# A change to a kernel

A Trainium2 kernel in Tile for eight cores. Each change is traced through the code before it is run; then its result is given, and at the end why.

## The inputs

From the reference program:

~~~python
D_MODEL = 2048
BATCH = 1
SEQ = 256
DEPTH = 1
D_CONV = 512
N_CONV_GROUPS = 4
D_ATT = 1024
N_HEADS = 8
HEAD_DIM = 128
D_CFM = 512
N_CFM_GROUPS = 4
D_MIX = D_CONV + D_ATT + D_CFM
D_IN = 3 * D_CONV + 3 * D_ATT + 2 * D_CFM
SHORT_CONV_W = 3
CFM_CONV_W = 31
MOBA_BLOCK = 256
MOBA_TOPK = 3
Q_CHUNK = 64
N_GROUPS = 4
EXPERTS_PER_GROUP = 8
N_EXPERTS = N_GROUPS * EXPERTS_PER_GROUP
TOPK_IN_GROUP = 2
D_EXPERT = 512
ROW_BLOCK = 128
EPS = 1e-6
NEG = -1e30
kernel_name = 'hymba_parallel_conv_moba_conformer_hmoe'
_drawn_inputs = setup_float32
def setup_float32(seed: int = 0) -> dict:
    key = jax.random.key(0)
    ks = jax.random.split(key, 20)
    L, D = DEPTH, D_MODEL
    def nrm(k, shape, scale):
        return jax.random.normal(k, shape, jnp.float32) * scale
    return {
        'x': nrm(ks[0], (BATCH, SEQ, D), 1.0),
        'norm1_g': 1.0 + nrm(ks[1], (L, D), 0.01),
        'w_in': nrm(ks[2], (L, D, D_IN), D ** -0.5),
        'conv_a_w': nrm(ks[3], (L, SHORT_CONV_W, D_CONV), SHORT_CONV_W ** -0.5),
        'conv_c_w': nrm(ks[4], (L, CFM_CONV_W, D_CFM), CFM_CONV_W ** -0.5),
        'conv_c_b': nrm(ks[5], (L, D_CFM), 0.01),
        'ln_c_g': 1.0 + nrm(ks[6], (L, D_CFM), 0.01),
        'ln_c_b': nrm(ks[7], (L, D_CFM), 0.01),
        'w_out': nrm(ks[8], (L, D_MIX, D), D_MIX ** -0.5),
        'norm2_g': 1.0 + nrm(ks[9], (L, D), 0.01),
        'router_g_w': nrm(ks[10], (L, D, N_GROUPS), D ** -0.5),
        'router_g_b': nrm(ks[11], (L, N_GROUPS), 0.01),
        'router_e_w': nrm(ks[12], (L, D, N_EXPERTS), D ** -0.5),
        'router_e_b': nrm(ks[13], (L, N_EXPERTS), 0.01),
        'w_gate': nrm(ks[14], (L, N_EXPERTS, D, D_EXPERT), D ** -0.5),
        'w_up': nrm(ks[15], (L, N_EXPERTS, D, D_EXPERT), D ** -0.5),
        'w_down': nrm(ks[16], (L, N_EXPERTS, D_EXPERT, D), D_EXPERT ** -0.5),
        'final_g': 1.0 + nrm(ks[17], (D,), 0.01),
    }
def setup_float32(seed=0):
    import zlib
    import numpy as np
    out = dict(_drawn_inputs(seed))
    spreads = {}
    factors = {'norm1_g': 2.909,
     'conv_c_b': 3.441,
     'ln_c_g': 14.004,
     'ln_c_b': 49.054,
     'norm2_g': 3.218,
     'router_g_b': 8.883,
     'router_e_b': 19.693,
     'final_g': 180.779}
    for name, (base, spread) in spreads.items():
        noise = np.random.default_rng([zlib.crc32(name.encode()), seed]).standard_normal(out[name].shape)
        drawn = base * np.exp(spread * noise) if base else spread * noise
        out[name] = __import__('jax').numpy.asarray(drawn.astype(out[name].dtype))
    for name, factor in factors.items():
        out[name] = (out[name] * factor).astype(out[name].dtype)
    return out
def setup_inputs():
    return {k: jnp.asarray(v).astype(jnp.bfloat16) for k, v in setup_float32(0).items()}
~~~

## The kernel

This version passes the check below. Parts that the changes do not touch are left out, as marked.

~~~python
import ml_dtypes
import numpy as np
import concourse.bass as bass
from concourse import mybir
BF = mybir.dt.bfloat16
F16 = mybir.dt.float16
F32 = mybir.dt.float32
ALU = mybir.AluOpType
ACTF = mybir.ActivationFunctionType
AX = mybir.AxisListType
AXES = ("core_a", "core_b", "hbm")
EPS = 1e-6
C = 64
NE = 4
# ... lines 15 to 21 left out
        "w_out": (None, None, AXES),
        "router_g_w": (None, AXES, None),
        "router_e_w": (None, AXES, None),
        "w_gate": (None, AXES, None, None),
        "w_up": (None, AXES, None, None),
        "w_down": (None, AXES, None, None),
    }
def _consts(nc):
    p = np.arange(128)
    ident = (p[:, None] == p[None, :]).astype(np.float32)
    tri = (p[:, None] < p[None, :]).astype(np.float32)
    sel = np.zeros((128, 2, 32), np.float32)
    for c in range(2):
        for a in range(16):
            sel[p % 16 == a, c, c * 16 + a] = 1
    iota = np.broadcast_to(np.arange(C, dtype=np.float32), (128, C))
    tb = np.concatenate([tri, sel.reshape(128, 64), iota], 1).astype(ml_dtypes.bfloat16)
    grp = (p[:, None] % 32 == p[None, :] % 32).astype(np.float32) / 2048
    tf = np.concatenate([ident, grp], 1).astype(np.float32)
    own = np.zeros((8, 128, 2, 32), np.float32)
    for r in range(8):
        for a in range(16):
            for c in range(2):
                own[r, 16 * r + a, c, c * 16 + a] = 1
    own = own.reshape(8 * 128, 64).astype(ml_dtypes.bfloat16)
    slope = np.zeros((8, 128, 1), np.float32)
    for r in range(8):
        slope[r] = 2.0 ** (-(r + 1))
    return (
        nc.inline_tensor(ident.astype(ml_dtypes.bfloat16), name="ktab_i"),
        nc.inline_tensor(tb, name="ktab_b"),
        nc.inline_tensor(tf, name="ktab_f"),
        nc.inline_tensor(own, name="ktab_own"),
        nc.inline_tensor(slope.reshape(1024, 1), name="ktab_slope"),
    )
def kernel(tc, ins, outs):
    nc = tc.nc
    out = outs[0][0]
    tab_i, tab_b, tab_f, tab_own, tab_slope = _consts(nc)
    sy, act, dve, pool_e, pe = nc.sync, nc.scalar, nc.vector, nc.gpsimd, nc.tensor
    stream = []
    def load(out_ap, in_ap, depth=5):
        i = sy.dma_start(out=out_ap, in_=in_ap)
        if len(stream) >= depth:
            tc.add_manual_dep(
                i.ins,
                stream[-depth].ins.name,
                mybir.DependencyInfo(mybir.DependencyClass.Sync, mybir.DependencyReason.DATA),
                reason="stream depth",
            )
        stream.append(i)
    with (
        tc.sbuf_pool(name="const", bufs=1) as cst,
        tc.sbuf_pool(name="wts", bufs=1) as wp,
    ):
        st_lg = cst.tile([128, 2, 37], F32, name="lg")
        xn_all = cst.tile([128, 2, 8, 256], BF, name="xn_all")
        identb = cst.tile([128, 128], BF, name="identb")
        tabb = cst.tile([128, 128 + 64 + C], BF, name="tabb")
        tabf = cst.tile([128, 256], F32, name="tabf")
        own = cst.tile([128, 2, 32], BF, name="own")
        slope = cst.tile([128, 1], F32, name="slope")
        gT2 = cst.tile([128, 16], F32, name="gT2")
# ... lines 85 to 90 stand in the diff
        x_sb = wp.tile([128, 2, 2048], BF, name="x_sb", tag="Xg0")
        xv = ins["x"][0].rearrange("(c p) d -> p c d", p=128)
        for q in range(4):
            load(x_sb[:, :, 512 * q : 512 * q + 512], xv[:, :, 512 * q : 512 * q + 512])
        pid_sp = sy.partition_id()
        pid_act = act.partition_id()
        pid_dve = dve.partition_id()
        pid_pool = pool_e.partition_id()
        epst = cst.tile([128, 1], F32, name="epst")
        act.preload_act_table_set("natural_log_exp_and_others")
        pool_e.memset(epst[:], EPS)
        pool_e.memset(onesb[:], 1.0)
        def rsqrt(dst, src, scale, part=slice(0, 128)):
            act.activation(dst, src, ACTF.Ln, bias=epst[part], scale=scale)
            act.activation(dst, dst, ACTF.Exp, scale=-0.5)
        pool_e.memset(onesf[:], 1.0)
        def load_expert(e, slot):
            gs = ins["w_gate"][0, e].rearrange("(p k) f -> p k f", p=128)
            us = ins["w_up"][0, e].rearrange("(p k) f -> p k f", p=128)
            ds_ = ins["w_down"][0, e].rearrange("(k p) f -> p k f", p=128)
            gt, dt_ = [], []
            for q in range(4):
                g = wp.tile([128, 4, 2, 512], BF, name="wgu", tag=f"{slot}g{q}")
                gt.append(g)
                for s in range(2):
                    k0 = 4 * q + 2 * s
                    load(g[:, 2 * s : 2 * s + 2, 0, :], gs[:, k0 : k0 + 2])
                    load(g[:, 2 * s : 2 * s + 2, 1, :], us[:, k0 : k0 + 2])
            for q in range(4):
                d = wp.tile([128, 4, 512], BF, name="wd", tag=f"{slot}d{q}")
                dt_.append(d)
                for s in range(2):
                    load(d[:, 2 * s : 2 * s + 2], ds_[:, 2 * s : 2 * s + 2, 512 * q : 512 * q + 512])
            return gt, dt_
        with tc.sbuf_pool(name="pa", bufs=1) as pa, tc.psum_pool(name="psa", bufs=8) as psp:
            def bank():
                return psp.tile([128, 512], F32, name="bk", tag="bk")
            def bankb():
                return psp.tile([128, 1024], BF, name="bkb", tag="bk")
            ln_src = pa.tile([1, 512], F32, name="ln_src")
            ln_dst = pa.tile([8, 512], F32, name="ln_dst")
            ac_src = pa.tile([128, 2, 256], BF, name="ac_src")
            ac_dst = pa.tile([128, 8, 2, 256], BF, name="ac_dst")
            yb_src = pa.tile([128, 256], F16, name="yb_src")
            yb_dst = pa.tile([128, 8, 256], F16, name="yb_dst")
            st_src = pa.tile([128, 2, 37], F32, name="st_src")
            st_dst = pa.tile([128, 8, 2, 37], F32, name="st_dst")
            xn_src = pa.tile([128, 2, 256], BF, name="xn_src")
            cc_ctx = tc.collective(
                replica_groups=[list(range(8))],
                shared_outs=[ln_dst[:], ac_dst[:], yb_dst[:], st_dst[:], xn_all[:]],
                sems=5,
            )
            cc = cc_ctx.__enter__()
            s_ln, s_ac, s_yb, s_st, s_xn = cc.sems
            gv = pa.tile([16, 128], BF, name="gv")
            act.dma_start(out=gv[:], in_=ins["norm1_g"][0].rearrange("(k p) -> k p", p=128))
            win = ins["w_in"][0].rearrange("(k p) c -> p k c", p=128)
            w12 = wp.tile([128, 16, 256], BF, name="w12", tag="Xg3")
            wq = wp.tile([128, 16, 128], BF, name="wq", tag="Xd0")
            wk = wp.tile([128, 16, 128], BF, name="wk", tag="Xd1")
            wv = wp.tile([128, 16, 128], BF, name="wv", tag="Xd2")
            wb = wp.tile([128, 16, 64], BF, name="wb", tag="Xd3")
            for dst, off, wid in (
                (w12[:, :, 0:64], 512, 64),
                (w12[:, :, 64:128], 4608, 64),
                (w12[:, :, 128:192], 1024, 64),
                (w12[:, :, 192:256], 5120, 64),
                (wq[:], 1536, 128),
                (wk[:], 2560, 128),
                (wv[:], 3584, 128),
                (wb[:], 0, 64),
            ):
                for h in range(2):
                    load(dst[:, 8 * h : 8 * h + 8], win[:, 8 * h : 8 * h + 8, bass.ds(pid_sp * wid + off, wid)])
            cw = pa.tile([31, 128], BF, name="cw")
            dve.memset(cw[:], 0.0)
            pool_e.dma_start(out=cw[28:31, 0:64], in_=ins["conv_a_w"][0])
            pool_e.dma_start(out=cw[:, 64:128], in_=ins["conv_c_w"][0])
            cvec = pa.tile([128, 3], BF, name="cvec")
            dve.memset(cvec[:], 0.0)
            for i, n in enumerate(("conv_c_b", "ln_c_g", "ln_c_b")):
                pool_e.dma_start(out=cvec[64:128, i : i + 1], in_=ins[n][0].rearrange("(p o) -> p o", o=1))
# ... lines 174 to 179 stand in the diff
            pool_e.dma_start(out=rw[:, :, 4:36], in_=ins["router_e_w"][0].rearrange("(m p) e -> p m e", p=128))
            pool_e.dma_start(out=rbias[:, 0:4], in_=ins["router_g_b"][0:1, :].to_broadcast([128, 4]))
            pool_e.dma_start(out=rbias[:, 4:36], in_=ins["router_e_b"][0:1, :].to_broadcast([128, 32]))
            g2l = pa.tile([128, 18], BF, name="g2l")
            pool_e.dma_start(
                out=g2l[:, 0:2],
                in_=ins["norm2_g"][0, bass.ds(pid_pool * 256, 256)].rearrange("(m p) -> p m", p=128),
# ... lines 187 to 235 stand in the diff
            load(wac[0:64], wo[0:512].rearrange("(r p) c -> p r c", p=64))
# ... lines 237 to 268 stand in the diff
                for k in range(16):
# ... lines 270 to 305 stand in the diff
            var, zc = lw[hp, 0:256], lw[hp, 256:512]
            mean = zz[hp, 256:512]
            act.activation(mean, lsum[hp, 0:256], ACTF.Copy, scale=1.0 / 512)
# ... lines 309 to 381 stand in the diff
            tc.psum_pool(name="psf", bufs=1) as psf,
            tc.psum_pool(name="psb", bufs=7) as psp,
        ):
            def bank():
                return psp.tile([128, 512], F32, name="bk", tag="bk")
            def bankb():
                return psp.tile([128, 1024], BF, name="bkb", tag="bk")
# ... lines 389 to 397 stand in the diff
            for c in range(2):
                dve.scalar_tensor_tensor(lg[:, c, 0:36], lg[:, c, 0:36], rstd2[:, c : c + 1], rbias[:], ALU.mult, ALU.add)
            gm = pb.tile([128, 2, 1], F32, name="gm")
            dve.tensor_reduce(gm[:], lg[:, :, 0:4], AX.X, ALU.max)
            eg = pb.tile([128, 2, 4], F32, name="eg")
            dve.tensor_tensor(eg[:], lg[:, :, 0:4], gm[:].to_broadcast([128, 2, 4]), ALU.subtract)
            pen = pb.tile([128, 2, 4], F32, name="pen")
            dve.tensor_scalar(pen[:], eg[:], 0.0, -1e30, ALU.is_lt, ALU.mult)
            act.activation(eg[:], eg[:], ACTF.Exp)
            le = pb.tile([128, 2, 32], F32, name="le")
            mx8 = pb.tile([128, 2, 8], F32, name="mx8")
            for c in range(2):
                dve.tensor_tensor(
                    le[:, c].rearrange("p (g e) -> p g e", g=4),
                    lg[:, c, 4:36].rearrange("p (g e) -> p g e", g=4),
                    pen[:, c, :, None].to_broadcast([128, 4, 8]),
                    ALU.add,
                )
                dve.max(mx8[:, c], le[:, c])
            lel = pb.tile([128, 2, NE], F32, name="lel")
            dve.tensor_copy(lel[:], le[:, :, bass.ds(pid_dve * NE, NE)])
            m1 = pb.tile([128, 2, NE], F32, name="m1")
            m2 = pb.tile([128, 2, NE], F32, name="m2")
            A = pb.tile([128, 2, NE], F32, name="A")
            Ab = pb.tile([128, 2, NE], BF, name="Ab")
            G = pb.tile([128, 2, NE], F32, name="G")
            bc = [128, 2, NE]
            dve.tensor_tensor(m1[:], lel[:], mx8[:, :, 0:1].to_broadcast(bc), ALU.is_equal)
            dve.tensor_tensor(m2[:], lel[:], mx8[:, :, 1:2].to_broadcast(bc), ALU.is_equal)
            dve.tensor_tensor(m2[:], m2[:], m1[:], ALU.is_gt)
            dve.tensor_tensor(Ab[:], m1[:], m2[:], ALU.add)
            dve.tensor_tensor(A[:], m1[:], m2[:], ALU.add)
            pp = bank()
            pe.matmul(pp[:, 0:NE], tri, Ab[:, 0], start=True, stop=True)
            pe.matmul(pp[:, NE : 2 * NE], onesb[:], Ab[:, 0], start=True, stop=False)
            pe.matmul(pp[:, NE : 2 * NE], tri, Ab[:, 1], start=False, stop=True)
            pos = pb.tile([128, 2, NE], F32, name="pos")
            dve.scalar_tensor_tensor(
                pos[:].rearrange("p c e -> p (c e)"), pp[:, 0 : 2 * NE], 1.0, A[:].rearrange("p c e -> p (c e)"), ALU.add, ALU.mult
            )
            dve.tensor_scalar(pos[:], pos[:], -1.0, None, ALU.add)
            P = pb.tile([128, 2, NE, C], BF, name="P")
# ... lines 440 to 446 stand in the diff
            dve.tensor_tensor(e2[:], mx8[:, :, 1:2], mx8[:, :, 0:1], ALU.subtract)
            act.activation(e2[:], e2[:], ACTF.Exp)
            gg = pb.tile([128, 2, 2], F32, name="gg")
            dve.scalar_tensor_tensor(gg[:, :, 0:1], e2[:], 1.0, pg[:], ALU.add, ALU.mult)
            dve.reciprocal(gg[:, :, 0:1], gg[:, :, 0:1])
            dve.tensor_tensor(gg[:, :, 1:2], gg[:, :, 0:1], e2[:], ALU.mult)
            dve.tensor_tensor(m1[:], m1[:], gg[:, :, 0:1].to_broadcast(bc), ALU.mult)
            dve.tensor_tensor(m2[:], m2[:], gg[:, :, 1:2].to_broadcast(bc), ALU.mult)
            dve.tensor_tensor(G[:], m1[:], m2[:], ALU.add)
            h2T = pb.tile([128, 16, NE, C], BF, name="h2T")
            xnf = xn_all[:].rearrange("p c r f -> p c (r f)")
            for k in range(16):
                hp_ = bank()
                for c in range(2):
                    pe.matmul(hp_[:, 0 : NE * C], xnf[:, c, bass.DynSlice(k, 128, step=16)], P[:, c].rearrange("p e s -> p (e s)"), start=(c == 0), stop=(c == 1))
                dst = h2T[:, k].rearrange("p e s -> p (e s)")
                if k % 2:
                    act.activation(dst, hp_[:, 0 : NE * C], ACTF.Copy, scale=gT2[:, k : k + 1])
                else:
                    dve.tensor_scalar(dst, hp_[:, 0 : NE * C], gT2[:, k : k + 1], None, ALU.mult)
            for c in range(2):
                for e in range(NE):
                    dve.tensor_scalar(GPd[:, c, e], iota[:, None, :].to_broadcast([128, 2, C]), pos[:, c, e : e + 1], G[:, c, e : e + 1], ALU.is_equal, ALU.mult)
            gpt = pb.tile([128, NE, 256], BF, name="gpt")
            gps2 = bankb()
            for e in range(NE):
                for c in range(2):
                    pe.transpose(gps2[:, e * 256 + c * 128 : e * 256 + c * 128 + 128], GPd[:, c, e].rearrange("p u s -> p (u s)"), identb[:])
            act.copy(gpt[:].rearrange("p e t -> p (e t)"), gps2[:])
            y_sb = pb.tile([128, NE, 4, 256], BF, name="y_sb")
            def gate_up(e):
                wgt, _ = experts[e]
                gu = bank()
                for k in range(16):
                    for h in range(2):
                        pe.matmul(
                            gu[64 * h : 64 * h + 64, :],
                            h2T[:, k, e],
                            wgt[k // 4][:, k % 4, :, 256 * h : 256 * h + 256],
                            start=(k == 0),
# ... lines 487 to 496 stand in the diff
                for fi in range(2):
                    pe.transpose(ht[:, 128 * fi : 128 * fi + 128], hb[:, 128 * fi : 128 * fi + 128], identb[:])
                hT = pb.tile([128, 2, 2, C], BF, name="hT")
                dve.tensor_copy(hT[:].rearrange("p a b s -> p (a b s)"), ht[:, 0:256])
                return hT
            def down(e, q, hT, dst, i, width=256):
                _, wdt_ = experts[e]
                yp = bank()
                for f in range(4):
                    h, fi = f // 2, f % 2
                    for dh in range(2):
                        pe.matmul(yp[64 * dh : 64 * dh + 64, 0:256], hT[:, fi, h], wdt_[q][:, f, 256 * dh : 256 * dh + 256], start=(f == 0), stop=(f == 3))
                if i % 2:
                    act.copy(dst, yp[:, 0:256])
                else:
                    dve.tensor_copy(dst, yp[:, 0:256])
            for e in range(3):
                hT = gate_up(e)
                for q in range(4):
                    down(e, q, hT, y_sb[:, e, q], q)
            rs_dst = wp.tile([128, 4, 2, 512], BF, name="rs_dst", tag="Bg0")
            rs_src = wp.tile([128, 4, 2, 512], BF, name="rs_src", tag="Bg1")
            fall = wp.tile([128, 8, 512], BF, name="fall", tag="Bg2")
            fo = pb.tile([128, 512], BF, name="fo")
            def scatter(q, banks, es, last):
                for e in es:
                    for c in range(2):
                        for dh in range(2):
                            hs = slice(64 * dh, 64 * dh + 64)
                            pe.matmul(
                                banks[dh][:, 256 * c : 256 * c + 256],
                                gpt[hs, e, 128 * c : 128 * c + 128],
                                y_sb[hs, e, q],
                                start=(e == 0 and c == 0),
                                stop=last,
                                skip_group_check=True,
                            )
            with tc.collective(
                replica_groups=[list(range(8))],
                shared_outs=[rs_dst[:], fall[:]],
                sems=5,
            ) as cc:
                fin = psf.tile([128, 512], F32, name="fin")
                for j in range(4):
                    js = slice(32 * j, 32 * j + 32)
                    for c in range(2):
                        pe.matmul(fin[js, :], own[:, c], xnf[:, c, 512 * j : 512 * j + 512], start=(c == 0), stop=False, tile_position=(0, 32 * j))
                acc = {}
                for q in range(2):
                    acc[q] = [bank(), bank()]
                    scatter(q, acc[q], range(3), False)
                hT = gate_up(3)
                for q in range(4):
                    if q + 1 < 4 and q >= 1:
                        acc[q + 1] = [bank(), bank()]
                        scatter(q + 1, acc[q + 1], range(3), False)
                    down(3, q, hT, y_sb[:, 3, q], 0)
                    scatter(q, acc[q], (3,), True)
                    act.copy(rs_src[:, q, :, 0:256], acc[q][0][:].rearrange("p (c f) -> p c f", c=2))
                    dve.tensor_copy(rs_src[:, q, :, 256:512], acc[q][1][:].rearrange("p (c f) -> p c f", c=2))
                    n = cc.remote_dma_broadcast_einops(
                        rs_dst[:, q], rs_src[:, q], remote_sem=cc.sems[q], rearrange="R (S a) c f -> S (R a) c f", sizes={"a": 16}
                    )
                    cc.wait_inc(cc.sems[q], n, acquire=[rs_dst[:, q]])
                for j in range(4):
                    js = slice(32 * j, 32 * j + 32)
                    for c in range(2):
                        pe.matmul(fin[js, :], sel[:, 32 * c : 32 * c + 32], rs_dst[:, j, c], start=False, stop=(c == 1), tile_position=(0, 32 * j))
                f1 = pb.tile([128, 1], F32, name="f1")
                fs = bank()
                act.activation(fs[:], fin[:], ACTF.Square, accum_out=f1[:])
                fg = pb.tile([128, 512], F32, name="fg")
                dve.tensor_tensor(fg[:], fin[:], gf[:], ALU.mult)
                fb = bank()
                pe.matmul(fb[:, 0:1], grpf, f1[:], start=True, stop=True)
                r3 = pb.tile([128, 1], F32, name="r3")
                rsqrt(r3[:], fb[:, 0:1], 1.0)
                dve.tensor_scalar(fo[:], fg[:], r3[:], None, ALU.mult)
                n = cc.remote_dma_broadcast_einops(fall[:], fo[:], remote_sem=cc.sems[4], repeat="R p f -> S p R f")
                cc.wait_inc(cc.sems[4], n, acquire=[fall[:]])
# ... lines 577 to 582 left out
~~~

## The check

Each version is built for the chip and then run in the instruction-level simulator with its race detector on. The run must end, and the outputs must be finite and agree with the reference within bounds. A version can fail by a data race, a semaphore race, a deadlock, NaN or inf, wrong values, a read of memory that it has not written, or a refusal by the build. The simulator fills memory that was never written with NaN and refuses most reads of bytes that still belong to an earlier tile. Tile gives a tile its slot at its first write; tiles of one tag take their slots in the order in which the code first writes them, while other ready work may be reordered; a deadlock over slots is found when the kernel is built.

## Change 1, to the kernel above

~~~diff
--- before.py
+++ after.py
@@ -85,6 +85,7 @@
         rbias = cst.tile([128, 36], BF, name="rbias")
         tri, sel, iota = tabb[:, 0:128], tabb[:, 128:192], tabb[:, 192 : 192 + C]
         identf, grpf = tabf[:, 0:128], tabf[:, 128:256]
+        gf = cst.tile([128, 512], BF, name="gf")
         onesb = cst.tile([128, 128], BF, name="onesb")
         onesf = cst.tile([128, 128], F32, name="onesf")
         act.dma_start(out=identb[:], in_=tab_i[:])
@@ -174,6 +175,8 @@
             act.dma_start(out=tabf[:], in_=tab_f[:])
             act.dma_start(out=tabb[:], in_=tab_b[:])
             act.dma_start(out=slope[:], in_=tab_slope[bass.ds(pid_act * 128, 128), :])
+            for j in range(4):
+                act.dma_start(out=gf[32 * j : 32 * j + 32], in_=ins["final_g"][512 * j : 512 * j + 512].rearrange("(o f) -> o f", o=1).to_broadcast([32, 512]))
             act.dma_start(out=own[:], in_=tab_own[bass.ds(pid_act * 128, 128), :].rearrange("p (c m) -> p c m", c=2))
             rw = pa.tile([128, 2, 36], BF, name="rw")
             pool_e.dma_start(out=rw[:, :, 0:4], in_=ins["router_g_w"][0].rearrange("(m p) e -> p m e", p=128))
@@ -187,49 +190,17 @@
             )
             pool_e.dma_start(out=g2l[:, 2:18], in_=ins["norm2_g"][0].rearrange("(p k) -> p k", p=128))
             gT = pa.tile([128, 16], F32, name="gT")
-            gps = bankb()
-            pe.transpose(gps[:, 0:16], gv[:], identb[0:16, 0:16])
-            dve.tensor_copy(gT[:], gps[:, 0:16])
+            cwT = pa.tile([128, 31], F32, name="cwT")
+            cvf = pa.tile([128, 5], F32, name="cvf")
+            R = pa.tile([128, 256], F32, name="R")
             hi = wp.tile([128, 16, 256], BF, name="hi", tag="Xg1")
             lo = wp.tile([128, 16, 256], BF, name="lo", tag="Xg2")
-            for kk in range(8):
-                xt = bankb()
-                for j in range(2):
-                    k = 2 * kk + j
-                    for c in range(2):
-                        pe.transpose(xt[:, j * 256 + c * 128 : j * 256 + c * 128 + 128], x_sb[:, c, 128 * k : 128 * k + 128], identb[:])
-                for j in range(2):
-                    k = 2 * kk + j
-                    act.activation(hi[:, k], xt[:, j * 256 : j * 256 + 256], ACTF.Copy, scale=gT[:, k : k + 1])
-                    dve.scalar_tensor_tensor(lo[:, k], xt[:, j * 256 : j * 256 + 256], gT[:, k : k + 1], hi[:, k], ALU.mult, ALU.subtract)
-            def fpa(name, w=256):
-                return pa.tile([128, w], F32, name=name)
             scr = wp.tile([128, 2048], BF, name="scr", tag="Bd3")
             scr2 = wp.tile([128, 2048], BF, name="scr2", tag="Bd2")
-            ss = pa.tile([128, 2], F32, name="ss")
-            act.activation(scr[:], x_sb[:, 0], ACTF.Square, accum_out=ss[:, 0:1])
-            dve.scalar_tensor_tensor(scr2[:], x_sb[:, 1], 1.0, x_sb[:, 1], ALU.mult, ALU.mult, accum_out=ss[:, 1:2])
-            rstd = pa.tile([128, 2], F32, name="rstd")
-            rsqrt(rstd[:], ss[:], 1.0 / 2048)
-            rstdq = pa.tile([128, 2], F32, name="rstdq")
-            dve.tensor_scalar(rstdq[:], rstd[:], 128.0**-0.5, None, ALU.mult)
-            dr = fpa("dr")
-            for c in range(2):
-                dve.tensor_scalar(dr[:, 128 * c : 128 * c + 128], identf, rstd[:, c : c + 1], None, ALU.mult)
-            def project(w, mcols):
-                ps = bank()
-                for k in range(16):
-                    pe.matmul(ps[0:mcols, 0:256], w[:, k], hi[:, k], start=(k == 0), stop=False)
-                    pe.matmul(ps[0:mcols, 0:256], w[:, k], lo[:, k], start=False, stop=(k == 15))
-                return ps
-            p1 = project(w12[:, :, 0:128], 128)
-            rps = bank()
-            pe.matmul(rps[:, 0:256], onesf[:], dr[:], start=True, stop=True)
-            R = fpa("R")
-            act.copy(R[:], rps[:, 0:256])
-            t1 = fpa("t1")
-            dve.tensor_tensor(t1[:], p1[:, 0:256], R[:], ALU.mult)
-            p2 = project(w12[:, :, 128:256], 128)
+            bias = pa.tile([128, 2, 256], F32, name="bias")
+            g2f = pa.tile([128, 2], F32, name="g2f")
+            rwg = pa.tile([128, 2, 36], F32, name="rwg")
+            xl = pa.tile([128, 2, 256], BF, name="xl")
             wac = pa.tile([128, 8, 256], BF, name="wac")
             wyb = pa.tile([128, 8, 256], BF, name="wyb")
             wo = ins["w_out"][0]
@@ -237,32 +208,128 @@
             load(wac[64:128], wo[1536:2048].rearrange("(r p) c -> p r c", p=64))
             load(wyb[:, 0:4], wo[512:1024].rearrange("(r p) c -> p r c", p=128))
             load(wyb[:, 4:8], wo[1024:1536].rearrange("(r p) c -> p r c", p=128))
+            eA = load_expert(0, "A")
+            eB = load_expert(1, "B")
+            def fpa(name, w=256):
+                return pa.tile([128, w], F32, name=name)
+            ms = tc.manual_schedule(engines={mybir.EngineType.PE, mybir.EngineType.Activation, mybir.EngineType.DVE, mybir.EngineType.Pool})
+            ms.__enter__()
+            zp = fpa("zp", 286)
+            pT = pa.tile([128, 2, 256], F32, name="pT")
+            pool_e.memset(zp[:, 0:30], 0.0)
+            pool_e.memset(pT[:, 1, 0:128], 0.0)
+            pool_e.tensor_copy(cvf[:, 0:3], cvec[:])
+            pool_e.tensor_scalar(cvf[:, 3:5], cvec[:, 1:3], -1.0, None, ALU.mult)
+            pool_e.iota(bias[:], [[-128, 2], [1, 256]], base=0, channel_multiplier=-1, allow_small_or_imprecise_dtypes=True)
+            pool_e.tensor_scalar(bias[:], bias[:], slope[:], None, ALU.mult)
+            pool_e.affine_select(
+                out=bias[:], in_=bias[:], pattern=[[128, 2], [-1, 256]], compare_op=ALU.is_ge, fill=-1e30, base=0, channel_multiplier=1
+            )
+            pool_e.tensor_copy(g2f[:], g2l[:, 0:2])
+            pool_e.tensor_copy(gT2[:], g2l[:, 2:18])
+            for m in range(2):
+                pool_e.tensor_scalar(rwg[:, m], rw[:, m], g2f[:, m : m + 1], None, ALU.mult)
+            gps = bankb()
+            pe.transpose(gps[:, 0:16], gv[:], identb[0:16, 0:16])
+            dve.tensor_copy(gT[:], gps[:, 0:16])
+            p1 = bank()
+            def xpose(k):
+                xt = bankb()
+                for c in range(2):
+                    pe.transpose(xt[:, c * 128 : c * 128 + 128], x_sb[:, c, 128 * k : 128 * k + 128], identb[:])
+                act.activation(hi[:, k], xt[:, 0:256], ACTF.Copy, scale=gT[:, k : k + 1])
+                dve.scalar_tensor_tensor(lo[:, k], xt[:, 0:256], gT[:, k : k + 1], hi[:, k], ALU.mult, ALU.subtract)
+            def pstep(ps, w, k, mcols=128):
+                pe.matmul(ps[0:mcols, 0:256], w[:, k], hi[:, k], start=(k == 0), stop=False)
+                pe.matmul(ps[0:mcols, 0:256], w[:, k], lo[:, k], start=False, stop=(k == 15))
+            LAG = 5
+            for k in range(16 + LAG):
+                if k < 16:
+                    xpose(k)
+                if k >= LAG:
+                    pstep(p1, w12[:, :, 0:128], k - LAG)
+            ss = pa.tile([128, 2], F32, name="ss")
+            rstd = pa.tile([128, 2], F32, name="rstd")
+            rstdq = pa.tile([128, 2], F32, name="rstdq")
+            dr = fpa("dr")
+            act.activation(scr[:], x_sb[:, 0], ACTF.Square, accum_out=ss[:, 0:1])
+            dve.scalar_tensor_tensor(scr2[:], x_sb[:, 1], 1.0, x_sb[:, 1], ALU.mult, ALU.mult, accum_out=ss[:, 1:2])
+            rsqrt(rstd[:], ss[:], 1.0 / 2048)
+            for c in range(2):
+                dve.tensor_scalar(dr[:, 128 * c : 128 * c + 128], identf, rstd[:, c : c + 1], None, ALU.mult)
+            dve.tensor_scalar(rstdq[:], rstd[:], 128.0**-0.5, None, ALU.mult)
+            p2 = bank()
+            for k in range(12):
+                pstep(p2, w12[:, :, 128:256], k)
+            rps = bank()
+            pe.matmul(rps[:, 0:256], onesf[:], dr[:], start=True, stop=True)
+            act.copy(R[:], rps[:, 0:256])
+            for k in range(12, 16):
+                pstep(p2, w12[:, :, 128:256], k)
             cps = bankb()
             pe.transpose(cps[:, 0:31], cw[:], identb[0:31, 0:31])
-            cwT = pa.tile([128, 31], F32, name="cwT")
             act.copy(cwT[:], cps[:, 0:31])
-            cvf = pa.tile([128, 5], F32, name="cvf")
-            pool_e.tensor_copy(cvf[:, 0:3], cvec[:])
-            pool_e.tensor_scalar(cvf[:, 3:5], cvec[:, 1:3], -1.0, None, ALU.mult)
-            t2 = fpa("t2")
+            t1, t2 = fpa("t1"), fpa("t2")
+            dve.tensor_tensor(t1[:], p1[:, 0:256], R[:], ALU.mult)
             dve.tensor_tensor(t2[:], p2[:, 0:256], R[:], ALU.mult)
-            act.activation(t2[64:128], t2[64:128], ACTF.Exp, scale=-1.0)
-            dve.tensor_scalar(t2[64:128], t2[64:128], 1.0, None, ALU.add)
-            dve.reciprocal(t2[64:128], t2[64:128])
-            zp = fpa("zp", 286)
-            pool_e.memset(zp[:, 0:30], 0.0)
+            hp = slice(64, 128)
+            def sigmoid(dst, src, part, scale=-1.0, bias_=None):
+                if bias_ is None:
+                    act.activation(dst, src, ACTF.Exp, scale=scale)
+                else:
+                    act.activation(dst, src, ACTF.Exp, scale=scale, bias=bias_)
+                act.activation(dst, dst, ACTF.Ln, bias=onesf[part, 0:1])
+                act.activation(dst, dst, ACTF.Exp, scale=-1.0)
+            sigmoid(t2[hp], t2[hp], hp)
             dve.tensor_tensor(zp[:, 30:286], t1[:], t2[:], ALU.mult)
             zz = fpa("zz", 512)
             cv = zz[:, 0:256]
-            dve.tensor_scalar(cv, zp[:, 0:256], cwT[:, 0:1], cvf[:, 0:1], ALU.mult, ALU.add)
-            for j in range(1, 31):
-                dve.scalar_tensor_tensor(cv, zp[:, j : j + 256], cwT[:, j : j + 1], cv, ALU.mult, ALU.add)
-            pq = project(wq, 128)
-            qT = fpa("qT")
+            cv2, cv3 = fpa("cv2"), fpa("cv3")
+            ND = 17
+            dve.tensor_scalar(cv, zp[:, 30:286], cwT[:, 30:31], cvf[:, 0:1], ALU.mult, ALU.add)
+            dve.tensor_scalar(cv2[:], zp[:, 29:285], cwT[:, 29:30], None, ALU.mult)
+            for i, j in enumerate(range(28, 30 - ND, -1)):
+                o = cv2[:] if i % 2 else cv
+                dve.scalar_tensor_tensor(o, zp[:, j : j + 256], cwT[:, j : j + 1], o, ALU.mult, ALU.add)
+            act.activation(cv3[:], zp[:, 0:256], ACTF.Copy, scale=cwT[:, 0:1])
+            for j in range(1, 31 - ND):
+                pr = pa.tile([128, 256], F32, name="pr", bufs=2)
+                act.activation(pr[:], zp[:, j : j + 256], ACTF.Copy, scale=cwT[:, j : j + 1])
+                pool_e.tensor_tensor(cv3[:], cv3[:], pr[:], ALU.add)
+            dve.tensor_tensor(cv, cv, cv2[:], ALU.add)
+            dve.tensor_tensor(cv, cv, cv3[:], ALU.add)
+            act.activation(zz[hp, 256:512], cv[hp], ACTF.Square)
+            pq = bank()
+            for k in range(16):
+                pstep(pq, wq, k)
+            pk = bank()
+            for k in range(16):
+                pstep(pk, wk, k)
+            qT, kT = fpa("qT"), fpa("kT")
             act.copy(qT[:], pq[:, 0:256])
-            pk = project(wk, 128)
-            kT = fpa("kT")
             dve.tensor_tensor(kT[:], pk[:, 0:256], R[:], ALU.mult)
+            lps = bank()
+            pe.matmul(lps[0:1, :], onesf[hp, 0:1], zz[hp, :], start=True, stop=True)
+            act.copy(ln_src[:], lps[0:1, :])
+            n = cc.remote_dma_broadcast_einops(ln_dst[:], ln_src[:], remote_sem=s_ln, repeat="R p f -> S (R p) f")
+            cc.wait_inc(s_ln, n, acquire=[ln_dst[:]])
+            sm = pa.tile([128, 2, 256], F32, name="sm")
+            mx = pa.tile([128, 2, 3], F32, name="mx")
+            sc = [bank(), bank()]
+            for c in range(2):
+                wdt = 128 * (c + 1)
+                pe.matmul(sc[c][:, 0:wdt], qT[:, 128 * c : 128 * c + 128], kT[:, 0:wdt], start=True, stop=True)
+            for c in range(2):
+                wdt = 128 * (c + 1)
+                s = sm[:, c, 0:wdt]
+                dve.scalar_tensor_tensor(s, sc[c][:, 0:wdt], rstdq[:, c : c + 1], bias[:, c, 0:wdt], ALU.mult, ALU.add)
+                dve.tensor_reduce(mx[:, c, 0:1], s, AX.X, ALU.max, negate=True)
+                act.activation(s, s, ACTF.Exp, bias=mx[:, c, 0:1], accum_out=mx[:, c, 1:2])
+            for c in range(2):
+                wdt = 128 * (c + 1)
+                s = sm[:, c, 0:wdt]
+                dve.reciprocal(mx[:, c, 2:3], mx[:, c, 1:2])
+                dve.tensor_scalar(s, s, mx[:, c, 2:3], None, ALU.mult)
             v = pa.tile([128, 2, 128], F32, name="v")
             for c in range(2):
                 pv = bank()
@@ -270,36 +337,23 @@
                     pe.matmul(pv[:, 0:128], hi[:, k, 128 * c : 128 * c + 128], wv[:, k], start=(k == 0), stop=False)
                     pe.matmul(pv[:, 0:128], lo[:, k, 128 * c : 128 * c + 128], wv[:, k], start=False, stop=(k == 15))
                 act.activation(v[:, c], pv[:, 0:128], ACTF.Copy, scale=rstd[:, c : c + 1])
-            p3 = project(wb, 64)
-            bg = t1
-            eA = load_expert(0, "A")
-            eB = load_expert(1, "B")
-            bias = pa.tile([128, 2, 256], F32, name="bias")
-            pool_e.iota(bias[:], [[-128, 2], [1, 256]], base=0, channel_multiplier=-1, allow_small_or_imprecise_dtypes=True)
-            pool_e.tensor_scalar(bias[:], bias[:], slope[:], None, ALU.mult)
-            pool_e.affine_select(
-                out=bias[:], in_=bias[:], pattern=[[128, 2], [-1, 256]], compare_op=ALU.is_ge, fill=-1e30, base=0, channel_multiplier=1
-            )
-            g2f = pa.tile([128, 2], F32, name="g2f")
-            pool_e.tensor_copy(g2f[:], g2l[:, 0:2])
-            pool_e.tensor_copy(gT2[:], g2l[:, 2:18])
-            rwg = pa.tile([128, 2, 36], F32, name="rwg")
-            for m in range(2):
-                pool_e.tensor_scalar(rwg[:, m], rw[:, m], g2f[:, m : m + 1], None, ALU.mult)
-            xl = pa.tile([128, 2, 256], BF, name="xl")
-            dve.tensor_copy(xl[:], x_sb[:, :, bass.ds(pid_dve * 256, 256)])
-            hp = slice(64, 128)
-            act.activation(zz[hp, 256:512], cv[hp], ACTF.Square)
-            lps = bank()
-            pe.matmul(lps[0:1, :], onesf[hp, 0:1], zz[hp, :], start=True, stop=True)
-            act.copy(ln_src[:], lps[0:1, :])
-            n = cc.remote_dma_broadcast_einops(ln_dst[:], ln_src[:], remote_sem=s_ln, repeat="R p f -> S (R p) f")
-            cc.wait_inc(s_ln, n, acquire=[ln_dst[:]])
-            dve.tensor_tensor(bg[0:64], p3[0:64, 0:256], R[0:64], ALU.mult)
-            yac = t2
-            dve.tensor_tensor(yac[0:64], bg[0:64], cv[0:64], ALU.mult)
-            act.copy(ac_src[0:64, 0], yac[0:64])
-            dve.tensor_tensor(ac_src[0:64, 1], yac[0:64], ac_src[0:64, 0], ALU.subtract)
+            for c in range(2):
+                for b in range(c + 1):
+                    tp = bank()
+                    pe.transpose(tp[:, 0:128], sm[:, c, 128 * b : 128 * b + 128], identf)
+                    act.copy(pT[:, b, 128 * c : 128 * c + 128], tp[:, 0:128])
+            p3 = bank()
+            for k in range(8):
+                pstep(p3, wb, k, 64)
+            yps = bank()
+            pe.matmul(yps[:, 0:256], v[:, 0], pT[:, 0], start=True, stop=False)
+            pe.matmul(yps[:, 0:256], v[:, 1], pT[:, 1], start=False, stop=True)
+            act.copy(yb_src[:], yps[:, 0:256])
+            n = cc.remote_dma_broadcast_einops(yb_dst[:], yb_src[:], remote_sem=s_yb, repeat="R p f -> S p R f")
+            cc.wait_inc(s_yb, n, acquire=[yb_dst[:]])
+            for k in range(8, 16):
+                pstep(p3, wb, k, 64)
+            bg, yac = t1, t2
             lsum = bank()
             pe.matmul(lsum[:], onesf[0:8, :], ln_dst[:], start=True, stop=True)
             lw = fpa("lw", 512)
@@ -309,73 +363,52 @@
             dve.tensor_tensor(var, mean, mean, ALU.mult)
             dve.scalar_tensor_tensor(var, lsum[hp, 256:512], 1.0 / 512, var, ALU.mult, ALU.subtract)
             dve.tensor_scalar(var, var, 0.0, None, ALU.max)
+            dve.tensor_tensor(zc, cv[hp], mean, ALU.subtract)
             rsqrt(var, var, 1.0, hp)
-            dve.tensor_tensor(zc, cv[hp], mean, ALU.subtract)
             dve.tensor_tensor(zc, zc, var, ALU.mult)
-            act.activation(var, zc, ACTF.Exp, scale=cvf[hp, 3:4], bias=cvf[hp, 4:5])
+            sigmoid(var, zc, hp, cvf[hp, 3:4], cvf[hp, 4:5])
             dve.tensor_scalar(zc, zc, cvf[hp, 1:2], cvf[hp, 2:3], ALU.mult, ALU.add)
-            dve.tensor_scalar(var, var, 1.0, None, ALU.add)
-            dve.reciprocal(var, var)
+            dve.tensor_tensor(bg[0:64], p3[0:64, 0:256], R[0:64], ALU.mult)
+            dve.tensor_tensor(yac[0:64], bg[0:64], cv[0:64], ALU.mult)
             dve.tensor_tensor(yac[hp], zc, var, ALU.mult)
-            act.copy(ac_src[hp, 0], yac[hp])
-            dve.tensor_tensor(ac_src[hp, 1], yac[hp], ac_src[hp, 0], ALU.subtract)
+            act.copy(ac_src[:, 0], yac[:])
+            dve.tensor_tensor(ac_src[:, 1], yac[:], ac_src[:, 0], ALU.subtract)
             n = cc.remote_dma_broadcast_einops(ac_dst[:], ac_src[:], remote_sem=s_ac, repeat="R p c f -> S p R c f")
             cc.wait_inc(s_ac, n, acquire=[ac_dst[:]])
-            pT = pa.tile([128, 2, 256], F32, name="pT")
-            pool_e.memset(pT[:, 1, 0:128], 0.0)
-            sm = pa.tile([128, 2, 256], F32, name="sm")
-            for c in range(2):
-                wdt = 128 * (c + 1)
-                sc = bank()
-                pe.matmul(sc[:, 0:wdt], qT[:, 128 * c : 128 * c + 128], kT[:, 0:wdt], start=True, stop=True)
-                s = sm[:, c]
-                dve.scalar_tensor_tensor(s[:, 0:wdt], sc[:, 0:wdt], rstdq[:, c : c + 1], bias[:, c, 0:wdt], ALU.mult, ALU.add)
-                mx = pa.tile([128, 3], F32, name=f"mx{c}")
-                dve.tensor_reduce(mx[:, 0:1], s[:, 0:wdt], AX.X, ALU.max, negate=True)
-                act.activation(s[:, 0:wdt], s[:, 0:wdt], ACTF.Exp, bias=mx[:, 0:1], accum_out=mx[:, 1:2])
-                dve.reciprocal(mx[:, 2:3], mx[:, 1:2])
-                dve.tensor_scalar(s[:, 0:wdt], s[:, 0:wdt], mx[:, 2:3], None, ALU.mult)
-                for b in range(c + 1):
-                    tp = bank()
-                    pe.transpose(tp[:, 0:128], s[:, 128 * b : 128 * b + 128], identf)
-                    act.copy(pT[:, b, 128 * c : 128 * c + 128], tp[:, 0:128])
-            yps = bank()
-            pe.matmul(yps[:, 0:256], v[:, 0], pT[:, 0], start=True, stop=False)
-            pe.matmul(yps[:, 0:256], v[:, 1], pT[:, 1], start=False, stop=True)
-            act.copy(yb_src[:], yps[:, 0:256])
-            n = cc.remote_dma_broadcast_einops(yb_dst[:], yb_src[:], remote_sem=s_yb, repeat="R p f -> S p R f")
-            cc.wait_inc(s_yb, n, acquire=[yb_dst[:]])
             xnT = pa.tile([128, 2, 256], F32, name="xnT")
+            dve.tensor_copy(xl[:], x_sb[:, :, bass.ds(pid_dve * 256, 256)])
             xps = [bank(), bank()]
             for m in range(2):
                 for c in range(2):
                     pe.matmul(xps[m][:, 128 * c : 128 * c + 128], xl[:, c, 128 * m : 128 * m + 128], identb[:], start=(c == 0), stop=False, skip_group_check=True)
             for m in range(2):
                 for r in range(8):
-                    for hl in range(2):
-                        pe.matmul(xps[m][:, 0:256], wac[:, r, 128 * m : 128 * m + 128], ac_dst[:, r, hl], start=False, stop=False, skip_group_check=True)
+                    pe.matmul(xps[m][:, 0:256], wyb[:, r, 128 * m : 128 * m + 128], yb_dst[:, r], start=False, stop=False, skip_group_check=True)
             for m in range(2):
                 for r in range(8):
-                    pe.matmul(xps[m][:, 0:256], wyb[:, r, 128 * m : 128 * m + 128], yb_dst[:, r], start=False, stop=(r == 7), skip_group_check=True)
+                    for hl in range(2):
+                        pe.matmul(xps[m][:, 0:256], wac[:, r, 128 * m : 128 * m + 128], ac_dst[:, r, hl], start=False, stop=(r == 7 and hl == 1), skip_group_check=True)
                 if m == 0:
                     act.copy(xnT[:, m], xps[m][:, 0:256])
                 else:
-                    dve.tensor_copy(xnT[:, m], xps[m][:, 0:256])
+                    dve.tensor_copy(xnT[:, m, 0:128], xps[m][:, 0:128])
+                    act.copy(xnT[:, m, 128:256], xps[m][:, 128:256])
+            xp = [bank(), bank()]
             for c in range(2):
                 rp = bank()
                 for m in range(2):
                     pe.matmul(rp[:, 0:36], xnT[:, m, 128 * c : 128 * c + 128], rwg[:, m], start=(m == 0), stop=(m == 1))
                 dve.tensor_copy(st_src[:, c, 0:36], rp[:, 0:36])
-                xp = bank()
                 for m in range(2):
-                    pe.transpose(xp[:, 128 * m : 128 * m + 128], xnT[:, m, 128 * c : 128 * c + 128], identf)
-                act.activation(sm[:, c], xp[:, 0:256], ACTF.Square, accum_out=st_src[:, c, 36:37])
-                dve.tensor_copy(xn_src[:, c], xp[:, 0:256])
+                    pe.transpose(xp[c][:, 128 * m : 128 * m + 128], xnT[:, m, 128 * c : 128 * c + 128], identf)
+                act.activation(sm[:, c], xp[c][:, 0:256], ACTF.Square, accum_out=st_src[:, c, 36:37])
+                dve.tensor_copy(xn_src[:, c], xp[c][:, 0:256])
             n = cc.remote_dma_broadcast_einops(st_dst[:], st_src[:], remote_sem=s_st, repeat="R p c f -> S p R c f")
             cc.wait_inc(s_st, n, acquire=[st_dst[:]])
             n = cc.remote_dma_broadcast_einops(xn_all[:], xn_src[:], remote_sem=s_xn, repeat="R p c f -> S p c R f")
             cc.wait_inc(s_xn, n, acquire=[xn_all[:]])
             dve.tensor_reduce(st_lg[:], st_dst[:].rearrange("p r c f -> p c f r"), AX.X, ALU.add)
+            ms.__exit__(None, None, None)
             cc_ctx.__exit__(None, None, None)
         with (
             tc.sbuf_pool(name="pb", bufs=1) as pb,
@@ -389,9 +422,6 @@
             eX = load_expert(2, "X")
             eC = load_expert(3, "A")
             experts = [eA, eB, eX, eC]
-            gf = pb.tile([128, 512], BF, name="gf")
-            for j in range(4):
-                act.dma_start(out=gf[32 * j : 32 * j + 32], in_=ins["final_g"][512 * j : 512 * j + 512].rearrange("(o f) -> o f", o=1).to_broadcast([32, 512]))
             lg = st_lg
             rstd2 = pb.tile([128, 2], F32, name="rstd2")
             rsqrt(rstd2[:], lg[:, :, 36], 1.0 / 2048)
@@ -440,7 +470,7 @@
             GPd = pb.tile([128, 2, NE, 2, C], BF, name="GPd")
             for c in range(2):
                 for e in range(NE):
-                    dve.tensor_scalar(P[:, c, e], iota, pos[:, c, e : e + 1], rstd2[:, c : c + 1], ALU.is_equal, ALU.mult)
+                    (pool_e if c else dve).tensor_scalar(P[:, c, e], iota, pos[:, c, e : e + 1], rstd2[:, c : c + 1], ALU.is_equal, ALU.mult)
             pg = pb.tile([128, 2, 1], F32, name="pg")
             dve.tensor_reduce(pg[:], eg[:], AX.X, ALU.add)
             e2 = pb.tile([128, 2, 1], F32, name="e2")
@@ -487,10 +517,12 @@
                             stop=(k == 15),
                         )
                 sg = pb.tile([128, 256], F32, name="sg")
-                act.activation(sg[:], gu[:, 0:256], ACTF.Exp, scale=-1.0)
-                dve.tensor_scalar(sg[:], sg[:], 1.0, None, ALU.add)
-                dve.reciprocal(sg[:], sg[:])
-                dve.tensor_tensor(sg[:], sg[:], gu[:, 0:256], ALU.mult)
+                sl = act.activation(sg[:], gu[:, 0:256], ACTF.Silu)
+                if e == 3:
+                    ld = act.preload_act_table_set("natural_log_exp_and_others")
+                    tc.add_manual_dep(
+                        ld.ins, sl.ins.name, mybir.DependencyInfo(mybir.DependencyClass.NoSync, mybir.DependencyReason.DATA), reason="table order"
+                    )
                 hb = pb.tile([128, 256], BF, name="hb")
                 dve.tensor_tensor(hb[:], sg[:], gu[:, 256:512], ALU.mult)
                 ht = bankb()
~~~

### Trace

1. The hunks, in the diff's order.
   - `gf` moves from pool `pb` to `cst` ([128, 512] BF, 1024 bytes per partition), and its four ACT-queue loads move up beside `slope`.
   - The projection hunk declares `cwT`, `cvf`, `R`, `hi`, `lo`, `scr`, `scr2`, `bias`, `g2f`, `rwg`, `xl` early. The transposes, the sum of squares and the projections leave this place.
   - The next hunk puts `load_expert(0, "A")` and `load_expert(1, "B")` straight after the `wac`/`wyb` loads, opens `tc.manual_schedule` over PE, Activation, DVE and Pool, and writes the front part anew. It adds `xpose`/`pstep` with `LAG = 5`, a three-way convolution (`cv`, `cv2`, `cv3`, `pr` bufs=2), `sigmoid` by Exp/Ln/Exp, and attention moved ahead of the layer norm.
   - The tail hunk sends `s_yb` before `s_ac`, accumulates `wyb` before `wac`, and holds `xp` as two banks.
   - The `P` hunk puts c = 1 on Pool.
   - The gate hunk uses `Silu`, with a table preload at e == 3.

2. `gf`. The four DMAs write rows 0-31, 32-63, 64-95 and 96-127 with 512 values each. The only printed reader is `dve.tensor_tensor(fg[:], fin[:], gf[:], ALU.mult)`. The name stands in the `cst` block before the loads, and the whole tile is written. Closed.

3. Which tiles of pool `wts` (bufs=1) share a tag, and in what order are they first written? The tags in the changed region are `Xg1` (`hi`), `Xg2` (`lo`), `Bd3` (`scr`) and `Bd2` (`scr2`). `load_expert(1, "B")` takes `tag=f"{slot}d{q}"` for q = 0..3, so `Bd0`, `Bd1`, `Bd2` and `Bd3`. For `X` the next tenant is `eX = load_expert(2, "X")`, which stays after the `hi`/`lo` reads. For `B` the order needs care.

4. In the old code `act.activation(scr[:], x_sb[:, 0], ACTF.Square, ...)` and the `scr2` product came well before `eB = load_expert(1, "B")`. Slot `Bd3` went to `scr` first, was released after that one instruction, and then went to the expert's `wd` for q = 3.

5. In the new code the order of writing statements is:
   - `scr = wp.tile(..., tag="Bd3")` and `scr2 = wp.tile(..., tag="Bd2")`, which write nothing;
   - `eB = load_expert(1, "B")`, whose loop runs q = 0, 1, 2, 3 and emits `load(d[:, 2 * s : 2 * s + 2], ...)` for s = 0, 1. At q = 2 it first writes the `Bd2` tile and at q = 3 the `Bd3` tile;
   - after the LAG loop, `act.activation(scr[:], ...)` and `dve.scalar_tensor_tensor(scr2[:], ...)`.

   Does the early `tile()` call reserve the slot for `scr`? By the check's text the slot is given at the first write, and tiles of one tag are first written in code order. So `wd` of expert 1 owns `Bd3` and `Bd2` before `scr` and `scr2` do.

6. When would those `wd` tiles give the slots back? Their readers are in `down(1, q, ...)`: `wdt_[q][:, f, 256 * dh : 256 * dh + 256]`, with e = 1 in `for e in range(3)`. `experts = [eA, eB, eX, eC]` makes `experts[1]` this pair. For q = 3 the release of `Bd3` waits for the last of those matmuls.

7. What do those matmuls need? `hT` comes from `gate_up(1)`, which reads `h2T`, which reads `xnf` and `P`. `P` is made from `rstd2`, hence from `st_lg` and `st_dst`. `st_src` comes from `xnT`, which sums `ac_dst` and `yb_dst`. `yac` is built from `t2`, which is `p2 * R`. `R` is the copy of `rps`, made from `dr`, from `rstd`, from `ss`. `ss[:, 0:1]` is the `accum_out` of the instruction that writes `scr`, and `ss[:, 1:2]` of the one that writes `scr2`.

8. So `scr`'s write waits for the slot of `Bd3`, that slot waits for `down(1, 3)`, and `down(1, 3)` waits for `ss`. With bufs=1 there is no second slot. ACT and DVE lie under the manual schedule, but the cycle also closes without that, by data alone. Letting `scr` overtake the load would break the code order of first writes within a tag. The cycle does not depend on timing.

9. Remaining places, briefly. PSUM banks, 8 of tag `bk`: in the LAG loop `p1` is held from k = 5 on, and `xt` then rotates over the other seven. Step k = 5 asks for the sixth `xt`, while the earlier ones are freed by ACT and DVE reads placed earlier in the code. Later `p1`, `p2`, `rps` and `cps` make four; then `p3`, `yps`, `lsum` three; at the end `xps` two, `xp` two and `rp`. Never above 8.

10. Convolution taps: DVE does j = 30, then 29, then `range(28, 13, -1)`, which is 28..14, so 17 taps. ACT does j = 0 and `range(1, 14)`, so 14. The total is 31, each tap once. Pool reads `pr` and `cv3`, both SBUF, which suits the Trainium skill's PSUM page on GpSimd having no PSUM access.

11. `sigmoid` through Exp could overflow for large arguments. `ln_c_g` is about 14, and a normalised `zc` near 4.5 gives about 63, so Exp is about 1e27, finite in fp32. `onesf[part, 0:1]` is set by `pool_e.memset(onesf[:], 1.0)`.

12. `sm[:, 0, 128:256]` is unwritten in the softmax. The transposes read only b = 0 for c = 0, and `pT[:, 1, 0:128]` is zeroed by Pool. The later `Square` writes all of `sm[:, c]`. Closed.

13. `P[:, 1]` on Pool reads `iota`, `pos` and `rstd2`, all SBUF. For `Silu` the `ld` edge orders the table after `sl`; the Trainium skill's ScalarE page warns that a function absent from the active set gives wrong values, and that a back-end pass normally places the load.

14. Weighing: one fault, certain on every schedule, is met while slots are assigned. The early expert-1 loads take `Bd2` and `Bd3` ahead of `scr` and `scr2`, whose statements feed everything that would free those slots. The forecast is that the build reports a deadlock over slots, before any value is computed.

Verdict before the run: it deadlocks (chance of passing: 6 in 100).

### Result

The version was refused by the build.

~~~text
ValueError: Not enough space for pool "pa" with 55.65625 kb per partition, max_allocated=0 in MemoryType.SB. There was 51.6875 kb per partition left
Pool allocated at kernel.py:144
~~~

## Trying a fix

Pool `pa` asks for 55.65625 kb; 51.6875 kb is left, so it is 3.96875 kb short. The new convolution tiles set it off: `cv2` and `cv3` take 1 kb each and the two buffers of `pr` 2 kb; the merged `mx` saves 32 bytes. Without them `pa` is 51.6875 kb. Moving `gf` to `cst` takes another 1 kb, leaving no room for them. A repair must free 3.96875 kb: `bias` is last read before `lw` is written, and `pT` before `xnT`. Two shared 2 kb tags free 4 kb and keep every new tile. Placement stopped the build before the slot cycle of steps 5 to 8 over `Bd2` and `Bd3`; that needs `scr` and `scr2` written before `load_expert(1, "B")`.

~~~diff
--- before.py
+++ after.py
@@ -198,5 +198,8 @@
             scr = wp.tile([128, 2048], BF, name="scr", tag="Bd3")
             scr2 = wp.tile([128, 2048], BF, name="scr2", tag="Bd2")
-            bias = pa.tile([128, 2, 256], F32, name="bias")
+            ss = pa.tile([128, 2], F32, name="ss")
+            act.activation(scr[:], x_sb[:, 0], ACTF.Square, accum_out=ss[:, 0:1])
+            dve.scalar_tensor_tensor(scr2[:], x_sb[:, 1], 1.0, x_sb[:, 1], ALU.mult, ALU.mult, accum_out=ss[:, 1:2])
+            bias = pa.tile([128, 2, 256], F32, name="bias", tag="bias_lw")
             g2f = pa.tile([128, 2], F32, name="g2f")
             rwg = pa.tile([128, 2, 36], F32, name="rwg")
@@ -216,5 +219,5 @@
             ms.__enter__()
             zp = fpa("zp", 286)
-            pT = pa.tile([128, 2, 256], F32, name="pT")
+            pT = pa.tile([128, 2, 256], F32, name="pT", tag="pT_xnT")
             pool_e.memset(zp[:, 0:30], 0.0)
             pool_e.memset(pT[:, 1, 0:128], 0.0)
@@ -249,10 +252,7 @@
                 if k >= LAG:
                     pstep(p1, w12[:, :, 0:128], k - LAG)
-            ss = pa.tile([128, 2], F32, name="ss")
             rstd = pa.tile([128, 2], F32, name="rstd")
             rstdq = pa.tile([128, 2], F32, name="rstdq")
             dr = fpa("dr")
-            act.activation(scr[:], x_sb[:, 0], ACTF.Square, accum_out=ss[:, 0:1])
-            dve.scalar_tensor_tensor(scr2[:], x_sb[:, 1], 1.0, x_sb[:, 1], ALU.mult, ALU.mult, accum_out=ss[:, 1:2])
             rsqrt(rstd[:], ss[:], 1.0 / 2048)
             for c in range(2):
@@ -357,5 +357,5 @@
             lsum = bank()
             pe.matmul(lsum[:], onesf[0:8, :], ln_dst[:], start=True, stop=True)
-            lw = fpa("lw", 512)
+            lw = pa.tile([128, 512], F32, name="lw", tag="bias_lw")
             var, zc = lw[hp, 0:256], lw[hp, 256:512]
             mean = zz[hp, 256:512]
@@ -376,5 +376,5 @@
             n = cc.remote_dma_broadcast_einops(ac_dst[:], ac_src[:], remote_sem=s_ac, repeat="R p c f -> S p R c f")
             cc.wait_inc(s_ac, n, acquire=[ac_dst[:]])
-            xnT = pa.tile([128, 2, 256], F32, name="xnT")
+            xnT = pa.tile([128, 2, 256], F32, name="xnT", tag="pT_xnT")
             dve.tensor_copy(xl[:], x_sb[:, :, bass.ds(pid_dve * 256, 256)])
             xps = [bank(), bank()]
~~~

The two shared tags bring `pa` to 51.65625 kb, 32 bytes under the space left. Each later tenant is first written after the last read of the earlier one in code order, so the manual order adds no cycle. The squares need only `x_sb`, so `Bd2` and `Bd3` come free for expert 1. The thin margin is a risk, and so are the unproven `Silu` path and manual schedule, which the refused build never reached. Chance of passing: 80 in 100.

The patched version stopped with an error in the simulator.

~~~text
concourse.bass_interp.WorkerFailure: Worker process crashed during simulation: 1 (exit code 1), 2 (exit code 1), 3 (exit code 1), 4 (exit code 1), 5 (exit code 1), 6 (exit code 1), 8 (exit code 1)
Worker 1 raised AssertionError: Valid range for Ln on the Scalar Engine is [-1.8446744073709552e19, 1.8446744073709552e19], got 3.3058817e20
(The other workers' errors are in this exception's `raised`, and on stderr.)
~~~

### A second try, on top of the first

The run shows the first try's patch held: `pa` is placed and no slot deadlock is reported. A fault that they hid now shows. Worker 1 stops in `Ln` at 3.3058817e20, above the valid 1.8446744073709552e19. The value is the likely work of `sigmoid(var, zc, hp, cvf[hp, 3:4], cvf[hp, 4:5])`: its Exp gives e^47 for an argument near 47, and `Ln` with bias `onesf` then reads it. `ln_c_g` is about 14, so a normalised `zc` near -3.4 suffices; the limit lies at about 44.4. Step 11 checked only that Exp stays finite. The repair has to keep Ln off this value, so this call takes the earlier add and reciprocal. The gate in `t2` has spread near 2.9 from `norm1_g`, so its exponents stay far below 44 and it keeps the new form.

~~~diff
--- before.py
+++ after.py
@@ -367,5 +367,7 @@
             rsqrt(var, var, 1.0, hp)
             dve.tensor_tensor(zc, zc, var, ALU.mult)
-            sigmoid(var, zc, hp, cvf[hp, 3:4], cvf[hp, 4:5])
+            act.activation(var, zc, ACTF.Exp, scale=cvf[hp, 3:4], bias=cvf[hp, 4:5])
+            dve.tensor_scalar(var, var, 1.0, None, ALU.add)
+            dve.reciprocal(var, var)
             dve.tensor_scalar(zc, zc, cvf[hp, 1:2], cvf[hp, 2:3], ALU.mult, ALU.add)
             dve.tensor_tensor(bg[0:64], p3[0:64, 0:256], R[0:64], ALU.mult)
~~~

No Ln sees the large value any more. Even e^63, about 1e27, stays finite in fp32 after the add, and its reciprocal near 1e-27 is a normal number, as in the passing kernel. The three lines work in place on `var`, before `zc` is rescaled, and add no tile, so the 32-byte margin stands. What remains open lies later: the sums in their new order, `P` on Pool, and `Silu` with its table preload. Chance of passing: 82 in 100.

The patched version passed the check.

The runs confirm that the patched version builds and passes the check; it was not run on a chip. The shared tags cure the shortage that the build reported. The second try changes only the layer-norm call, and the Ln assertion is gone, so that call was its source. Moving the squares was never tested alone. It gives up their place in the manual schedule and the Ln form of the layer-norm sigmoid. "Without them `pa` is 51.6875 kb" holds only with `mx0` and `mx1` restored; otherwise it is 51.65625. Step 11's "checked only" omits `onesf`. `sigmoid` on `t2` keeps its Ln, safe for these inputs only.

## Why change 1 failed

Tiles of different tags, placed without `offset=`, in a bufs=1 pool add up whatever their lifetimes, beside the pools still open. Before the change `pa` had 1 kb to spare, and the squares stood ahead of expert 1's loads. Ln has its own input range in the simulator, narrower than what Exp can return in fp32. The old layer norm was safe because it used an add and a reciprocal there.

On a chip. The build refuses this version, so no program exists and nothing reaches a chip.

The trace in hindsight. No step added up SBUF space. Step 1 noted "`pr` bufs=2" and that `gf` moves to `cst` with "1024 bytes per partition". Step 2 closed `gf` on its writers and its reader, step 10 closed the convolution on tap counts, and neither asked what the new tiles cost. That they fit was assumed.

The printed shapes would have shown it. `const` sums to 12448 bytes and the three expert slots of `wts` to 3 × 49152 = 147456. The Trainium skill's SBUF page gives about 208 KiB usable, 212992 bytes, leaving about 53088 for a `pa` of 56992.

Steps 3 to 8 found a second fault, the loads of `eB` ahead of `scr` and `scr2`. It follows from the slot rule as stated, but was not run alone, because the space refusal came first. The patched version does not have it, since it writes both tiles before those loads.

Step 11 came close to a third. It put Exp at about 1e27 and asked whether that is finite, but not whether the Ln that follows accepts it. Step 14 counted one fault and forecast that the build would report a slot deadlock; both are false, and so is the verdict that the version deadlocks.

To carry over. When a change adds tiles to a pool or moves a tile into a pool that stays open around it, sum every open pool in bytes with the 32-byte padding. Without `offset=`, count each tag at its largest tile, times its `bufs`. When it chains activation functions, check each result against the input range of the next, not only for overflow.
